# Expert loop of the mixture stage: order of the row-weight sums in the first tile step, and overlap of the second-to-last expert's own tile with its first further tile

A Trainium2 kernel in raw Bass, reviewed for correctness before it was run.

## The reference

~~~python
import math
import jax, jax.numpy as jnp
from jax import lax
import numpy as np
D_MODEL = 1024
BATCH = 1
SEQ = 512
DEPTH = 1
DEC_BATCH = 8
DEC_SEQ = 1
PAST_LEN = 4096
PAGE_SIZE = 128
D_MIX = D_MODEL
D_SSM = D_MIX // 2
D_GMLP = D_MIX - D_SSM
SSM_GROUP = 16
N_SSM_GROUPS = D_SSM // SSM_GROUP
SSM_STATE = 64
CHUNK = 128
N_GMLP_HEADS = 4
GMLP_HEAD = D_GMLP // N_GMLP_HEADS
N_EXPERT_GROUPS = 4
EXPERTS_PER_GROUP = 8
N_EXPERTS = N_EXPERT_GROUPS * EXPERTS_PER_GROUP
TOP_K_INNER = 2
D_EXPERT = D_MODEL // 2
D_IN = 2 * D_SSM + 2 * D_GMLP
EPS = 1e-6
DT_MIN = 1e-3
DT_MAX = 1e-1
kernel_name = 'hymba_s5_gmlp_hmoe_step'
def _rmsnorm(x, g):
    xf = x.astype(jnp.float32)
    y = xf * lax.rsqrt(jnp.mean(xf * xf, axis=-1, keepdims=True) + EPS) * g.astype(jnp.float32)
    return y.astype(x.dtype)
def _cplx_affine_combine(e1, e2):
    a1r, a1i, b1r, b1i = e1
    a2r, a2i, b2r, b2i = e2
    ar = a2r * a1r - a2i * a1i
    ai = a2r * a1i + a2i * a1r
    br = a2r * b1r - a2i * b1i + b2r
    bi = a2r * b1i + a2i * b1r + b2i
    return (ar, ai, br, bi)
def _ssm(xa, h0_re, h0_im, lam_re, lam_im, log_dt, b_re, b_im, c_re, c_im, d_skip):
    f32 = jnp.float32
    lam_re = lam_re.astype(f32)
    lam_im = lam_im.astype(f32)
    dt = jnp.exp(log_dt.astype(f32))[:, None]
    mag = jnp.exp(lam_re * dt)
    ang = lam_im * dt
    lb_re = mag * jnp.cos(ang)
    lb_im = mag * jnp.sin(ang)
    den = lam_re * lam_re + lam_im * lam_im
    nr = lb_re - 1.0
    ni = lb_im
    k_re = (nr * lam_re + ni * lam_im) / den
    k_im = (ni * lam_re - nr * lam_im) / den
    b_re = b_re.astype(f32)
    b_im = b_im.astype(f32)
    bb_re = k_re[:, :, None] * b_re - k_im[:, :, None] * b_im
    bb_im = k_re[:, :, None] * b_im + k_im[:, :, None] * b_re
    bu_re = jnp.einsum('nlgh,gph->nlgp', xa, bb_re)
    bu_im = jnp.einsum('nlgh,gph->nlgp', xa, bb_im)
    h0_re = h0_re.astype(f32)
    h0_im = h0_im.astype(f32)
    bu_re = bu_re.at[:, 0].add(lb_re * h0_re - lb_im * h0_im)
    bu_im = bu_im.at[:, 0].add(lb_re * h0_im + lb_im * h0_re)
    a_re = jnp.broadcast_to(lb_re, bu_re.shape)
    a_im = jnp.broadcast_to(lb_im, bu_im.shape)
    _, _, h_re, h_im = lax.associative_scan(_cplx_affine_combine, (a_re, a_im, bu_re, bu_im), axis=1)
    y = (jnp.einsum('nlgp,ghp->nlgh', h_re, c_re.astype(f32))
         - jnp.einsum('nlgp,ghp->nlgh', h_im, c_im.astype(f32))
         + d_skip.astype(f32) * xa)
    return y, h_re[:, -1], h_im[:, -1]
def _spatial_gate(v, w_s, b_s):
    n, l = v.shape[0], v.shape[1]
    n_chunks = -(-l // CHUNK)
    pad = n_chunks * CHUNK - l
    vp = jnp.pad(v, ((0, 0), (0, pad), (0, 0), (0, 0)))
    vp = vp.reshape(n, n_chunks, CHUNK, N_GMLP_HEADS, GMLP_HEAD)
    mask = jnp.tril(jnp.ones((CHUNK, CHUNK), dtype=bool))
    w = jnp.where(mask[None], w_s, jnp.zeros_like(w_s)).astype(v.dtype)
    s = jnp.einsum('hij,ncjhd->ncihd', w, vp) + jnp.transpose(b_s).astype(v.dtype)[None, None, :, :, None]
    return s.reshape(n, n_chunks * CHUNK, N_GMLP_HEADS, GMLP_HEAD)[:, :l]
def _moe(h, p):
    f32 = jnp.float32
    n, l, d = h.shape
    t = h.reshape(n * l, d)
    gl = (t @ p['w_router_group']).astype(f32) + p['b_router_group'].astype(f32)
    pg = jax.nn.softmax(gl, axis=-1)
    gi = jnp.argmax(gl, axis=-1)
    p_top = jnp.take_along_axis(pg, gi[:, None], axis=1)
    el = ((t @ p['w_router_expert']).astype(f32) + p['b_router_expert'].astype(f32))
    el = el.reshape(-1, N_EXPERT_GROUPS, EXPERTS_PER_GROUP)
    el_sel = jnp.take_along_axis(el, gi[:, None, None], axis=1)[:, 0]
    pe = jax.nn.softmax(el_sel, axis=-1)
    wv, wi = lax.top_k(pe, TOP_K_INNER)
    wv = wv / jnp.sum(wv, axis=-1, keepdims=True) * p_top
    eidx = gi[:, None] * EXPERTS_PER_GROUP + wi
    combine = jnp.einsum('tk,tke->te', wv, jax.nn.one_hot(eidx, N_EXPERTS, dtype=f32)).astype(t.dtype)
    out = jnp.zeros_like(t)
    for e in range(N_EXPERTS):
        a = t @ p['w_gate'][e]
        u = t @ p['w_up'][e]
        out = out + combine[:, e:e + 1] * ((jax.nn.silu(a) * u) @ p['w_down'][e])
    return out.reshape(n, l, d)
def _layer(x, h0_re, h0_im, p):
    n, l = x.shape[0], x.shape[1]
    dt = x.dtype
    hn = _rmsnorm(x, p['norm1_g'])
    z = hn @ p['w_in']
    xa, ga, ub, vb = jnp.split(z, [D_SSM, 2 * D_SSM, 2 * D_SSM + D_GMLP], axis=-1)
    xa_f = xa.astype(jnp.float32).reshape(n, l, N_SSM_GROUPS, SSM_GROUP)
    y_a, h_re, h_im = _ssm(xa_f, h0_re, h0_im, p['lam_re'], p['lam_im'], p['log_dt'],
                           p['ssm_b_re'], p['ssm_b_im'], p['ssm_c_re'], p['ssm_c_im'], p['ssm_d'])
    y_a = (jax.nn.gelu(y_a.reshape(n, l, D_SSM), approximate=False)
           * jax.nn.sigmoid(ga.astype(jnp.float32))).astype(dt)
    ub = jax.nn.gelu(ub, approximate=False)
    vb = jax.nn.gelu(vb, approximate=False).reshape(n, l, N_GMLP_HEADS, GMLP_HEAD)
    vb = _rmsnorm(vb, p['gmlp_norm_g'])
    s = _spatial_gate(vb, p['gmlp_w_s'], p['gmlp_b_s'])
    y_b = ub * s.reshape(n, l, D_GMLP)
    mix = jnp.concatenate([_rmsnorm(y_a, p['out_norm_ssm_g']), _rmsnorm(y_b, p['out_norm_gmlp_g'])], axis=-1)
    x = x + mix @ p['w_out']
    x = x + _moe(_rmsnorm(x, p['norm2_g']), p)
    return x, h_re, h_im, vb.reshape(n, l, D_GMLP)
def setup_inputs(seed: int = 0) -> dict:
    key = jax.random.key(seed)
    ks = jax.random.split(key, 32)
    f32 = jnp.float32
    nrm = lambda k, shape, scale: jax.random.normal(k, shape, f32) * scale
    n_idx = jnp.arange(SSM_STATE, dtype=f32)
    inp = {}
    inp['x_prompt'] = nrm(ks[0], (BATCH, SEQ, D_MODEL), 1.0)
    inp['x_sample'] = nrm(ks[1], (DEC_BATCH, DEC_SEQ, D_MODEL), 1.0)
    inp['state_ssm_re'] = nrm(ks[2], (DEPTH, DEC_BATCH, N_SSM_GROUPS, SSM_STATE), 0.5)
    inp['state_ssm_im'] = nrm(ks[3], (DEPTH, DEC_BATCH, N_SSM_GROUPS, SSM_STATE), 0.5)
    inp['norm1_g'] = 1.0 + nrm(ks[4], (DEPTH, D_MODEL), 0.01)
    inp['w_in'] = nrm(ks[5], (DEPTH, D_MODEL, D_IN), D_MODEL ** -0.5)
    inp['lam_re'] = -0.5 + nrm(ks[6], (DEPTH, N_SSM_GROUPS, SSM_STATE), 0.01)
    inp['lam_im'] = math.pi * n_idx + nrm(ks[7], (DEPTH, N_SSM_GROUPS, SSM_STATE), 0.01)
    inp['log_dt'] = jax.random.uniform(ks[8], (DEPTH, N_SSM_GROUPS), f32, math.log(DT_MIN), math.log(DT_MAX))
    inp['ssm_b_re'] = nrm(ks[9], (DEPTH, N_SSM_GROUPS, SSM_STATE, SSM_GROUP), (2 * SSM_GROUP) ** -0.5)
    inp['ssm_b_im'] = nrm(ks[10], (DEPTH, N_SSM_GROUPS, SSM_STATE, SSM_GROUP), (2 * SSM_GROUP) ** -0.5)
    inp['ssm_c_re'] = nrm(ks[11], (DEPTH, N_SSM_GROUPS, SSM_GROUP, SSM_STATE), (2 * SSM_STATE) ** -0.5)
    inp['ssm_c_im'] = nrm(ks[12], (DEPTH, N_SSM_GROUPS, SSM_GROUP, SSM_STATE), (2 * SSM_STATE) ** -0.5)
    inp['ssm_d'] = nrm(ks[13], (DEPTH, N_SSM_GROUPS, SSM_GROUP), 1.0)
    inp['gmlp_norm_g'] = 1.0 + nrm(ks[14], (DEPTH, N_GMLP_HEADS, GMLP_HEAD), 0.01)
    inp['gmlp_w_s'] = nrm(ks[15], (DEPTH, N_GMLP_HEADS, CHUNK, CHUNK), CHUNK ** -0.5)
    inp['gmlp_b_s'] = 1.0 + nrm(ks[16], (DEPTH, N_GMLP_HEADS, CHUNK), 0.1)
    inp['out_norm_ssm_g'] = 1.0 + nrm(ks[17], (DEPTH, D_SSM), 0.01)
    inp['out_norm_gmlp_g'] = 1.0 + nrm(ks[18], (DEPTH, D_GMLP), 0.01)
    inp['w_out'] = nrm(ks[19], (DEPTH, D_MIX, D_MODEL), D_MIX ** -0.5)
    inp['norm2_g'] = 1.0 + nrm(ks[20], (DEPTH, D_MODEL), 0.01)
    inp['w_router_group'] = nrm(ks[21], (DEPTH, D_MODEL, N_EXPERT_GROUPS), D_MODEL ** -0.5)
    inp['b_router_group'] = nrm(ks[22], (DEPTH, N_EXPERT_GROUPS), 0.01)
    inp['w_router_expert'] = nrm(ks[23], (DEPTH, D_MODEL, N_EXPERTS), D_MODEL ** -0.5)
    inp['b_router_expert'] = nrm(ks[24], (DEPTH, N_EXPERTS), 0.01)
    inp['w_gate'] = nrm(ks[25], (DEPTH, N_EXPERTS, D_MODEL, D_EXPERT), D_MODEL ** -0.5)
    inp['w_up'] = nrm(ks[26], (DEPTH, N_EXPERTS, D_MODEL, D_EXPERT), D_MODEL ** -0.5)
    inp['w_down'] = nrm(ks[27], (DEPTH, N_EXPERTS, D_EXPERT, D_MODEL), D_EXPERT ** -0.5)
    inp['final_norm_g'] = 1.0 + nrm(ks[28], (D_MODEL,), 0.01)
    return inp
def reference(x_prompt, x_sample, state_ssm_re, state_ssm_im, norm1_g, w_in, lam_re, lam_im, log_dt,
              ssm_b_re, ssm_b_im, ssm_c_re, ssm_c_im, ssm_d, gmlp_norm_g, gmlp_w_s, gmlp_b_s,
              out_norm_ssm_g, out_norm_gmlp_g, w_out, norm2_g, w_router_group, b_router_group,
              w_router_expert, b_router_expert, w_gate, w_up, w_down, final_norm_g):
    sdt = state_ssm_re.dtype
    xp = x_prompt
    xs = x_sample
    re_p, im_p, re_s, im_s, v_s = [], [], [], [], []
    zeros_state = jnp.zeros((x_prompt.shape[0], N_SSM_GROUPS, SSM_STATE), jnp.float32)
    for i in range(DEPTH):
        p = dict(norm1_g=norm1_g[i], w_in=w_in[i], lam_re=lam_re[i], lam_im=lam_im[i], log_dt=log_dt[i],
                 ssm_b_re=ssm_b_re[i], ssm_b_im=ssm_b_im[i], ssm_c_re=ssm_c_re[i], ssm_c_im=ssm_c_im[i],
                 ssm_d=ssm_d[i], gmlp_norm_g=gmlp_norm_g[i], gmlp_w_s=gmlp_w_s[i], gmlp_b_s=gmlp_b_s[i],
                 out_norm_ssm_g=out_norm_ssm_g[i], out_norm_gmlp_g=out_norm_gmlp_g[i], w_out=w_out[i],
                 norm2_g=norm2_g[i], w_router_group=w_router_group[i], b_router_group=b_router_group[i],
                 w_router_expert=w_router_expert[i], b_router_expert=b_router_expert[i],
                 w_gate=w_gate[i], w_up=w_up[i], w_down=w_down[i])
        xp, hr_p, hi_p, _ = _layer(xp, zeros_state, zeros_state, p)
        xs, hr_s, hi_s, vrows = _layer(xs, state_ssm_re[i], state_ssm_im[i], p)
        re_p.append(hr_p.astype(sdt))
        im_p.append(hi_p.astype(sdt))
        re_s.append(hr_s.astype(sdt))
        im_s.append(hi_s.astype(sdt))
        v_s.append(vrows)
    y_prompt = _rmsnorm(xp, final_norm_g)
    y_sample = _rmsnorm(xs, final_norm_g)
    return (y_prompt, y_sample, jnp.stack(re_p), jnp.stack(im_p), jnp.stack(re_s), jnp.stack(im_s), jnp.stack(v_s))
_drawn_inputs = setup_inputs
def setup_inputs(seed=0):
    import zlib
    import numpy as np
    out = dict(_drawn_inputs(seed))
    spreads = {}
    factors = {'norm1_g': 4.18,
     'lam_re': 4.241,
     'gmlp_norm_g': 5.839,
     'out_norm_ssm_g': 6.797,
     'out_norm_gmlp_g': 6.647,
     'norm2_g': 3.692,
     'b_router_group': 4.774,
     'b_router_expert': 5.1,
     'final_norm_g': 5.466}
    for name, (base, spread) in spreads.items():
        noise = np.random.default_rng([zlib.crc32(name.encode()), seed]).standard_normal(out[name].shape)
        drawn = base * np.exp(spread * noise) if base else spread * noise
        out[name] = __import__('jax').numpy.asarray(drawn.astype(out[name].dtype))
    for name, factor in factors.items():
        out[name] = (out[name] * factor).astype(out[name].dtype)
    return out
~~~

## The kernel before

This version passed the check below.

Parts that the change does not touch are left out, as marked.

~~~python
import itertools
import math
from contextlib import ExitStack
import concourse.bass as bass
from concourse import mybir
D = 1024
DS = 512
NP_, NS = 512, 8
NTOK = NP_ + NS
NT = 5
ROWS = [128, 128, 128, 128, NS]
KD = D // 128
NQ, NST = 16, 128
T = 4
NB = NP_ // T
UC = NB + 2 * NS
YC = NB + NS
HC = YC + 1
HALF = NTOK // 2
NH = 4
NG, EPG, NE = 4, 8, 32
DE = 512
C = 64
NX = 2 * NTOK // C
NSLOT, UNIT = 12, 4096
FRONT_SLOTS = 6
ARENA = FRONT_SLOTS * UNIT
LAST_SLOT = 49296
RING_BYTES = 2048
EPS = 1e-6
EMPTY = 2048
ROW = DE + 4
TWO_PI = 2.0 * math.pi
TWO_PI_IN, PI_IN = 6.283185, 3.1415925
MAGIC = 12582912.0
# ... lines 36 to 38 left out
BIG = 1e38
def build(nc, a, o):
    f32, i32, bf16 = mybir.dt.float32, mybir.dt.int32, mybir.dt.bfloat16
    ALU, ACT, AX = mybir.AluOpType, mybir.ActivationFunctionType, mybir.AxisListType
    ctx = ExitStack()
    with ctx:
        def sb(name, shape, dt=f32):
            return ctx.enter_context(nc.sbuf_tensor(name, shape, dt))
        def sem(name):
            return ctx.enter_context(nc.semaphore(name))
        x2_d = nc.dram_tensor("x2_d", (2 * NTOK, ROW), f32, kind="Internal").ap()
        y2_d = nc.dram_tensor("y2_d", (2 * NTOK, D), f32, kind="Internal").ap()
# ... lines 51 to 68 left out
        QT = at_word(0, NQ, 2, 160)
        MT = at_word(5120, NQ, 128)
        U = at_word(7168, NQ, UC)
        H = at_word(9472, 2, NQ, HC)
# ... lines 73 to 82 left out
        CT = at_word(17440, 2, NQ, 16)
        xTg = at_word(17952, KD, NTOK)
        PT = at_word(17952, NQ, 2, NST)
# ... lines 86 to 99 left out
        WT = at_word(47176, NH, 128)
# ... lines 101 to 152 left out
        LG = early(0, NT, 36)
# ... lines 154 to 210 left out
        WQ = D // 4
# ... lines 212 to 214 left out
        psA = ctx.enter_context(nc.psum_tensor("psA", [128, 4, 512], f32))
        psB = ctx.enter_context(nc.psum_tensor("psB", [128, 4, 512], f32))
# ... lines 217 to 258 left out
        ORDER = (0, 4, 1, 2, 3)
        LAST_PS = [psA[:, 0:2, :], psB[:, 0:2, :], psA[:, 2:4, :], psB[:, 2:4, :], psA[:, 0, 0:D // 4]]
        ROW_SUMS = psA[:, 1, 0:1]
        KEPT = 4
        PRIOR = {6: 2, 7: 3 + 1, 9: 3, 10: 2}
        PIECES = {0: ((0, 1), (1, 2), (2, 4)), 1: ((0, 2), (2, 4))}
        UNITS = [(0, 0), (0, 1)]
# ... lines 266 to 272 left out
        X_ROWS = [3, 2]
        IN_GROUP = [0, 1, 2, 2, 3, 3, 3, 3]
# ... lines 275 to 280 left out
        def xsrc(t):
            return (a["x_prompt"][0, t * 128:(t + 1) * 128, :] if t < 4
                    else a["x_sample"].rearrange("b l d -> (b l) d"))
        def u_copy(ql, e, half):
            ps = (psA, psB)[half]
            src = ps[32 * ql:32 * ql + 32, :, 0:256].rearrange("p (m h) (b j) -> p j m h b", h=2, j=T)[:, 3 - e]
            dst = U[32 * e:32 * e + 32, :, NS:NS + NB].rearrange("p (x l) (h b) -> p l x h b", l=4, h=2)[:, ql, 2 * half:2 * half + 2]
            return dst, src
        U_SAMPLE = {3: 0, 0: NS + NB}
        def u_sample(ql, e, half):
            at, ps = U_SAMPLE[e], (psA, psB)[half]
            src = ps[32 * ql:32 * ql + 32, :, 256:256 + NS].rearrange("p (m h) n -> p h m n", h=2)[:, 1]
# ... lines 293 to 303 left out
        def _(sp):
# ... lines 305 to 334 left out
            unit(7, (ring[7], a["w_out"][0]))
            def load_blocks(q, k0, k1):
                e, j = UNITS[q]
                s = q % NSLOT
# ... lines 339 to 387 left out
            def load_piece(q, n):
# ... lines 389 to 391 left out
                sp.dma_start(ring[s][:, 2 * DE * k0:2 * DE * k1],
                             (w_dn[e] if j == 2 else w_gu[2 * e + j])[:, 2 * DE * k0:2 * DE * k1]).then_inc(w_full[s], 16)
            sp.wait_ge(gu_part, 1)
            load_piece(NSLOT, 0)
# ... lines 396 to 400 left out
            load_piece(NSLOT + 1, 0)
            sp.wait_ge(gu_ps, 1)
            load_piece(NSLOT + 1, 1)
            for q in range(NSLOT + 2, 3 * NE):
# ... lines 405 to 407 left out
                elif j_old == 1:
                    sp.wait_ge(gu_ps, e_old + 1)
                else:
                    sp.wait_ge(dn_ps, e_old + 1)
                load(q)
            sp.wait_ge(dn_ps, NE - 3)
            sp.dma_start(gfb, a["final_norm_g"].unsqueeze(0).to_broadcast([128, D])).then_inc(rest_in, 16)
            sp.wait_ge(gu_ps, NE - 2)
            sp.wait_ge(tokens_rdy, 3)
            for k in range(4):
# ... lines 418 to 434 left out
        def _(act):
            A = nc.scalar.activation
# ... lines 437 to 601 left out
            act.wait_ge(cw3_rdy, 1)
            def further(x0, x1, other):
                with act.If(x0 < x1), act.Fori(x0, x1) as x:
                    act.wait_ge(xx_gu, x + 1)
                    A(xsg[64:128], other[0:64, 1, :], ACT.Silu, scale=xxg[0:64, DE:DE + 1]).then_inc(xx_sg, 1)
                    act.wait_ge(xx_hT, x + 1)
                    A(xhT, other[:, 2, 0:256].rearrange("p (k c) -> p k c", k=4), ACT.Copy).then_inc(xx_hTev, 1)
            def tile_step(s, u, before=True):
                ps, other = (psA, psB)[u], (psA, psB)[1 - u]
                x0 = act.value_load(xb[0:1, bass.ds(s, 1)], min_val=0, max_val=NX)
                x1 = act.value_load(xb[0:1, bass.ds(s + 1, 1)], min_val=0, max_val=NX)
                further(x0, x1, other)
                act.wait_ge(gu_ps, s + 1)
                if before:
                    act.wait_ge(h_done, s)
                A(sg[64:128], ps[0:64, 1, :], ACT.Silu, scale=root_of[0:64, u:u + 1]).then_inc(sg_rdy, 1)
                if before:
                    tail(s - 1, 1 - u)
# ... lines 620 to 632 left out
            further(x0, x1, psB)
            act.wait_ge(gu_ps, NE - 1)
            act.wait_ge(h_done, NE - 2)
            A(sg[64:128], psA[0:64, 1, :], ACT.Silu, scale=root_of[0:64, 0:1]).then_inc(sg_rdy, 1)
            further(x1, x2_, psA)
            act.wait_ge(hT_ps, NE - 1)
            A(hT[:, 0, :, :], psA[:, 2, 0:256].rearrange("p (k c) -> p k c", k=4), ACT.Copy).then_inc(hT_ev, 1)
            act.wait_ge(gu_ps, NE)
            act.wait_ge(h_done, NE - 1)
            A(sg[64:128], psB[0:64, 1, :], ACT.Silu, scale=root_of[0:64, 1:2]).then_inc(sg_rdy, 1)
            A(fx[:, 0:1], epsc[:, :], ACT.Sqrt)
            act.wait_ge(hT_ps, NE)
# ... lines 645 to 660 left out
        def _(dve):
            V = nc.vector
# ... lines 663 to 667 left out
            def tt(out, x, y, op):
                return V.tensor_tensor(out, x, y, op)
            def ts(out, x, s1, s2, op1, op2=None):
                return V.tensor_scalar(out, x, s1, s2, op1) if op2 is None else V.tensor_scalar(out, x, s1, s2, op1, op2)
            V.memset(epsc[:, :], EPS)
# ... lines 673 to 706 left out
            P = lambda r, e: Lp[:, r, :, e]
# ... lines 708 to 808 left out
            for w in range(4):
                q4 = slice(4 * w, 4 * w + 4)
                B = [T4[:, w % 2, k].rearrange("p (q b) -> p q b", q=4) for k in range(4)]
                F = [T4[:, w % 2, k] for k in range(4)]
# ... lines 813 to 972 left out
            def add_half(h):
                dve.wait_ge(o_ps, NT + h)
                half = x2[:, 3, 512 * h:512 * h + 512]
                tt(half, own[3][:, h, :], half, ALU.add).then_inc(o_ev, 1)
            dve.wait_ge(x_in[1], X_ROWS[1] * 16)
            add_half(0)
# ... lines 979 to 995 left out
            R = lambda j: rs[:, j, :]
            tt(ex[:, :, 0:NG], LG[:, :, 0:NG], R(0).unsqueeze(2).to_broadcast([128, NT, NG]), ALU.subtract)
            tt(ex[:, :, NG], m8[:, :, 1], m8[:, :, 0], ALU.subtract).then_inc(ex_in, 1)
            W = lambda ap: ap.rearrange("p t j -> p (t j)")
            xt, xs, d, one = (xrow[:, m, :] for m in range(4))
            V.memset(xb[0:1, 0:1], 0)
            dve.wait_ge(tot_ps, 1)
            link(V.tensor_scalar(xt, psB[:, 2, 0:NE], 1.0 / C, -(C / 2 + 0.5) / C, ALU.mult, ALU.add))
            link(V.tensor_scalar(xt, xt, MAGIC, None, ALU.add))
            link(V.tensor_scalar(xt, xt, -MAGIC, 0.0, ALU.add, ALU.max))
            link(V.tensor_tensor_scan(xs, one32, xt, 0.0, ALU.mult, ALU.add))
            V.tensor_copy(xb[0:1, 1:NE + 1], xs[0:1]).then_inc(xslot_rdy, 1)
            link(tt(d, xs, xt, ALU.subtract))
            over = xprod.rearrange("p a e -> p (a e)")[:, 0:2 * NT * 8].rearrange("p (a k) -> p a k", k=8)
            link(tt(over, W(Wp).unsqueeze(2).to_broadcast([128, 2 * NT, 8]), thr.unsqueeze(1).to_broadcast([128, 2 * NT, 8]), ALU.is_ge))
            link(V.tensor_reduce(W(Wq), over, AX.X, ALU.add))
            V.tensor_scalar(W(Wm), W(Wq), 0.5, None, ALU.is_lt)
            link(V.scalar_tensor_tensor(W(Wr), W(Wq), float(-C), W(Wp), ALU.mult, ALU.add))
            tt(row_oh.rearrange("p t j c -> p (t j) c"), rank_at.unsqueeze(1).to_broadcast([128, 2 * NT, C]),
               W(Wr).unsqueeze(2).to_broadcast([128, 2 * NT, C]), ALU.is_equal)
            link(tt(xprod, oh12.rearrange("p t j e -> p (t j) e"), d.unsqueeze(1).to_broadcast([128, 2 * NT, NE]), ALU.mult))
            first, tile = xtile[:, 0, :], xtile[:, 1, :]
            link(V.tensor_reduce(first, xprod, AX.X, ALU.add))
            link(tt(tile, first, W(Wq), ALU.add))
            link(V.scalar_tensor_tensor(tile, W(Wq), 1.0, tile, ALU.min, ALU.mult))
            link(V.tensor_scalar(tile, tile, -1.0, None, ALU.add))
            link(tt(xoh, iot[:, 0:NX + 1].unsqueeze(1).to_broadcast([128, 2 * NT, NX + 1]),
                    tile.unsqueeze(2).to_broadcast([128, 2 * NT, NX + 1]), ALU.is_equal))
            tt(xentry, xoh.unsqueeze(3).to_broadcast([128, 2 * NT, NX + 1, 2]),
               vals.rearrange("p t j w -> p (t j) w").unsqueeze(2).to_broadcast([128, 2 * NT, NX + 1, 2]), ALU.mult).then_inc(xslot_rdy, 1)
            def gated_by(out, silu, up, root):
                return V.scalar_tensor_tensor(out, up, root, silu, ALU.mult, ALU.mult)
            def turned_rows(out, ps):
                by_half = lambda v: v.rearrange("p (h j) c -> p h j c", h=2)
                return tt(by_half(out), ps.rearrange("p (j h c) -> p h j c", h=2, c=C),
                          by_half(g2.unsqueeze(2).to_broadcast([128, KD, C])), ALU.mult)
            def xT_copy(s, u):
                dve.wait_ge(xgT_ps, s + 1)
                V.tensor_copy(root_of[:, u:u + 1], xg[s % 4][:, DE:DE + 1])
                turned_rows(xgT if s < NE - 1 else xgT_last, (psA, psB)[u][:, 0, :]).then_inc(xgT_ev, 1)
            def further_xT(x, ps):
                dve.wait_ge(xtbl_rdy, 1)
                dve.wait_ge(xx_T, x + 1)
                turned_rows(xxgT, ps[:, 0, :]).then_inc(xx_Tev, 1)
            def further(x0, x1, ps, other, turned=False):
                with dve.If(x0 < x1), dve.Fori(x0, x1) as x:
                    if not turned:
                        further_xT(x, ps)
                    dve.wait_ge(xx_sg, x + 1)
                    gated_by(xhh[0:64], xsg[64:128], other[64:128, 1, :], xxg[64:128, DE:DE + 1]).then_inc(xx_h, 1)
                    dve.wait_ge(xx_dn, x + 1)
                    V.scalar_tensor_tensor(xyst, other[:, 0, :], cwx, xyst, ALU.mult, ALU.add).then_inc(xx_y, 1)
                    if turned:
                        with dve.If(x + 1 < x1):
                            further_xT(x + 1, ps)
            def rows_done(s):
# ... lines 1052 to 1054 left out
                V.scalar_tensor_tensor(yst[:, u, :], (psA, psB)[u][:, 3, :], cw_of[:, s:s + 1], xg[s % 4][:, 0:DE], ALU.mult, ALU.add).then_inc(y_cp, 1)
            def tile_step(s, done=True):
                u = s % 2
                ps, other = (psA, psB)[u], (psA, psB)[1 - u]
                x0 = dve.value_load(xb[0:1, s:s + 1], min_val=0, max_val=NX)
                x1 = dve.value_load(xb[0:1, s + 1:s + 2], min_val=0, max_val=NX)
                further(x0, x1, ps, other)
                dve.wait_ge(sg_rdy, s + 1)
                if s:
                    dve.wait_ge(hT_ps, s)
                gated_by(hh[0:64], sg[64:128], ps[64:128, 1, :], root_of[64:128, u:u + 1]).then_inc(h_done, 1)
                xT_copy(s + 1, 1 - u)
                if done:
                    rows_done(s - 1)
            def first_xT_copy():
                dve.wait_ge(xgT_ps, 1)
                for h, ready in enumerate((xgT_half, xgT_ev)):
                    if h:
                        V.tensor_copy(root_of[:, 0:1], xg[0][:, DE:DE + 1])
                    tt(xgT[:, 4 * h:4 * h + 4, :], psA[:, 0, :].rearrange("p (j h c) -> p h j c", h=2, c=C)[:, h],
                       g2[:, 4 * h:4 * h + 4].unsqueeze(2).to_broadcast([128, 4, C]), ALU.mult).then_inc(ready, 1)
            first_xT_copy()
            dve.wait_ge(xtbl_ps, 1)
            rows_of(tblx, psA[:, 3, 128:512], NX + 1).then_inc(xtbl_rdy, 1)
            dve.wait_ge(xtbl_rdy, 1)
            dve.wait_ge(ex_out, 1)
            link(V.tensor_reduce(R(1), ex[:, :, 0:NG], AX.X, ALU.add))
            link(V.reciprocal(R(2), R(1)))
            link(V.tensor_scalar(R(3), ex[:, :, NG], 1.0, None, ALU.add))
            link(V.reciprocal(R(3), R(3)))
            link(V.scalar_tensor_tensor(cw[:, 0, :], R(3), 2.0, R(2), ALU.mult, ALU.mult))
            link(tt(cw[:, 1, :], cw[:, 0, :], ex[:, :, NG], ALU.mult))
            link(V.tensor_copy(cw_left.rearrange("p (t j) -> p t j", j=2), cw.rearrange("p j t -> p t j")))
            for k in range(3):
                link(V.tensor_copy(cw_parts[:, k], cw_left))
                if k < 2:
                    link(V.tensor_copy(cw_back, cw_parts[:, k]))
                    link(tt(cw_left, cw_left, cw_back, ALU.subtract))
            link(tt(cw_own, cw_parts, W(Wm).unsqueeze(1).to_broadcast([128, 3, 2 * NT]), ALU.mult))
            by_part = lambda v, n: v.rearrange("p w k -> p k w").unsqueeze(2).to_broadcast([128, 2 * NT, n, 3])
            tt(cw_entry, oh12.rearrange("p t j e -> p (t j) e").unsqueeze(3).to_broadcast([128, 2 * NT, NE, 3]), by_part(cw_own, NE), ALU.mult)
            tt(cw_xentry, xoh.unsqueeze(3).to_broadcast([128, 2 * NT, NX + 1, 3]), by_part(cw_parts, NX + 1), ALU.mult).then_inc(cw3_rdy, 1)
            dve.wait_ge(cw_ps, 1)
            V.tensor_reduce(cw_all, psA[:, 3, 0:3 * (NE + NX + 1)].rearrange("p (e w) -> p e w", w=3), AX.X, ALU.add).then_inc(cw_rdy, 1)
            dve.wait_ge(cw_rdy, 1)
            V.memset(eps4, 4 * EPS)
            tile_step(0, done=False)
            tile_step(1, done=False)
            dve.wait_ge(zero_out, 32)
            dve.wait_ge(tokens_rdy, 1)
            link(V.tensor_copy(last_token, tbl[0:C, NE - 2:NE, 0]))
            def picks_of(k):
                return V.tensor_scalar(picks[64 * k:64 * k + 64, 0:NTOK], tokens, last_token[:, k:k + 1], None, ALU.is_equal)
            picks_of(0)
            picks_of(1).then_inc(picks_rdy, 1)
            dve.wait_ge(picks_rdy, 1)
            rows_done(0)
            tile_step(2)
            dve.wait_ge(tokens_rdy, 2)
            V.tensor_reduce(same_row, ident[:, :].rearrange("p (q r) -> p r q", q=4), AX.X, ALU.add).then_inc(picks_rdy, 1)
            for s in range(3, NE - 2):
                tile_step(s)
            xT_copy(NE - 1, 1)
            x0, x1, x2_ = (dve.value_load(xb[0:1, NE - 2 + k:NE - 1 + k], min_val=0, max_val=NX) for k in range(3))
            with dve.If(x0 < x1):
                further_xT(x0, psA)
            rows_done(NE - 3)
            further(x0, x1, psA, psB, turned=True)
            dve.wait_ge(sg_rdy, NE - 1)
            dve.wait_ge(hT_ps, NE - 2)
            gated_by(hh[0:64], sg[64:128], psA[64:128, 1, :], root_of[64:128, 0:1]).then_inc(h_done, 1)
            further(x1, x2_, psB, psA)
            dve.wait_ge(sg_rdy, NE)
            dve.wait_ge(hT_ps, NE - 1)
            gated_by(hh[0:64], sg[64:128], psB[64:128, 1, :], root_of[64:128, 1:2]).then_inc(h_done, 1)
            def keep_rows(s):
                u = s % 2
                dve.wait_ge(dn_ps, s + 1)
                for h in range(2):
                    at = slice(C * h, C * h + C)
# ... lines 1135 to 1164 left out
        def _(pool):
            G = nc.gpsimd
# ... lines 1167 to 1174 left out
            link(G.affine_select(out=ident[:, :], in_=ident[:, :], compare_op=ALU.not_equal, fill=1.0, base=0,
                                 pattern=[[-1, 128]], channel_multiplier=1))
            G.iota(idx, [[1, NB]], base=0, channel_multiplier=0, allow_small_or_imprecise_dtypes=True).then_inc(consts, 1)
            G.memset(ones_m, 1.0)
            G.memset(dec, 0.0)
# ... lines 1180 to 1203 left out
            G.affine_select(out=trib, in_=trib, compare_op=ALU.is_gt, fill=0.0, base=0,
                            pattern=[[1, 128]], channel_multiplier=-1)
            G.iota(iot, [[1, C]], base=0, channel_multiplier=0, allow_small_or_imprecise_dtypes=True).then_inc(iota_rdy, 1)
            pool.wait_ge(st_out, 16 * 5)
            pool.wait_ge(sum_rt, 2)
            at = rank_at.rearrange("p (g k i) -> p g k i", g=2, k=16)
            G.iota(at[:, :, :, 0], [[32, 2], [1, 16]], base=0, channel_multiplier=0, allow_small_or_imprecise_dtypes=True)
            G.iota(at[:, :, :, 1], [[32, 2], [-1, 16]], base=31, channel_multiplier=0, allow_small_or_imprecise_dtypes=True)
            for j in range(2):
                ins = G.iota(rowid[:, :, j], [[128, NT]], base=j * NTOK - EMPTY, channel_multiplier=1,
                             allow_small_or_imprecise_dtypes=True)
            ins.then_inc(vals_rdy, 1)
            pool.wait_ge(x2_out, 16 * (NT + 1))
            pool.wait_ge(root_out, 16 * NT)
            pool.wait_ge(tbl_rdy, 1)
            def gather(dst, rows_ap):
                return G.indirect_dma_start(out=dst, out_offset=None, in_=x2_d[:, :],
                                            in_offset=bass.IndirectOffsetOnAxis(ap=rows_ap, axis=0),
                                            bounds_check=2 * NTOK - 1, oob_is_err=False)
            def scatter(src, rows_ap):
                return G.indirect_dma_start(out=y2_d.rearrange("t (h n) -> (t h) n", h=2),
                                            out_offset=bass.IndirectOffsetOnAxis(ap=rows_ap, axis=0),
                                            in_=src, in_offset=None, bounds_check=4 * NTOK - 1, oob_is_err=False)
            def wait_before(signal, count):
                count = count if isinstance(count, int) else pool.to_reg(count)
# ... lines 1229 to 1235 left out
            def fetch_further(x):
# ... lines 1237 to 1242 left out
                gather(xxg, igx[:, 0:1]).then_inc(xx_in, 16)
            def further(x0, x1):
                with pool.If(x0 < x1), pool.Fori(x0, x1) as x:
                    wait_before(xx_y, x + 1)
                    scatter(xyst, igx[:, 1:2]).then_inc(xx_out, 16)
                    with pool.If(x + 1 < x1):
                        fetch_further(x + 1)
            def tile_step(s):
                x0, x1, x_next = (pool.value_load(xb[0:1, s + k:s + k + 1], min_val=0, max_val=NX) for k in range(3))
                further(x0, x1)
# ... lines 1253 to 1260 left out
            pool.wait_ge(lg_ps, NT)
            G.iota(tokens, [[2, NTOK]], base=0, channel_multiplier=0, allow_small_or_imprecise_dtypes=True).then_inc(tokens_rdy, 1)
            pool.wait_ge(zero_out, 32)
            pool.wait_ge(tokens_rdy, 1)
            pool.wait_ge(cw3_rdy, 1)
            fetch(3)
            pool.wait_ge(cw_rdy, 1)
            x_first = pool.value_load(xb[0:1, 1:2], min_val=0, max_val=NX)
            with pool.If(x_first > 0):
# ... lines 1270 to 1288 left out
        def _(pe):
            def mm(out, lhsT, rhs, start, stop):
                return nc.tensor.matmul(out, lhsT, rhs, start=start, stop=stop, skip_group_check=True)
            def tr(out, in_):
                p = in_.shape[0]
                b0 = in_.base_partition() if callable(in_.base_partition) else in_.base_partition
                return nc.tensor.transpose(out, in_, ident[b0:b0 + p, b0:b0 + p])
            def keep_busy(n, out=psB[:, 1, 0:128]):
                for k in range(n):
                    mm(out, ident[:, :], ident[:, :], True, True)
            pe.wait_ge(consts, 1)
            keep_busy(9)
            for k in range(KD):
                pe.wait_ge(xg_rdy, k + 1)
                if k == 7:
                    pe.wait_ge(consts, 2)
                    pe.wait_ge(diag_rdy, 1)
                    for t in range(4):
                        mm(psB[:, 0, 128 * t:128 * t + 128], ones_m, diag[:, t, :], True, True)
                    mm(psB[:, 1, 0:NS], ones_m[0:NS], diag[0:NS, 4, 0:NS], True, True).then_inc(rs_ps, 1)
                for t in range(4):
                    ins = mm(psA[:, t, :], xTg[:, k, 128 * t:128 * t + 128], as8(6)[:, k, :], k == 0, k == KD - 1)
# ... lines 1311 to 1315 left out
            ins.then_inc(vbp_ps, 1)
            def to_T(ps, b, w, m, halves, first=None):
                for k in range(KD):
                    if first:
# ... lines 1320 to 1323 left out
            BLOCKS, EVEN = ((0, 256), (256, NTOK)), ((0, HALF), (HALF, NTOK))
            pe.wait_ge(w_full[7], 16)
            for m in range(4):
# ... lines 1327 to 1330 left out
                if m == 3:
                    pe.wait_ge(z4_rdy, 1)
                to_T((psA, psB)[m // 2], 2 * (m % 2), as8(7), m, BLOCKS, hn_rdy if m == 0 else None).then_inc(xa_ps, 1)
            pe.wait_ge(ptst_rdy, 1)
            pe.wait_ge(ua_copied, 2)
# ... lines 1336 to 1387 left out
            def y_wave(ql):
# ... lines 1389 to 1394 left out
                for m in range(4):
# ... lines 1396 to 1398 left out
                    mm(out, QT[:, q, 0, 32:160], H[:, 0, q, 0:YC], False, False)
                    ins = mm(out, QT[:, q, 1, 32:160], H[:, 1, q, 0:YC], False, True)
                ins.then_inc(y_ps, 1)
            def sums(sq, ready):
                pe.wait_ge(ready, 5)
                for j in range(2):
                    ins = mm(psA[:, j, 0:HALF], ones_m, sq[:, 0, HALF * j:HALF * j + HALF], True, True)
                ins.then_inc(sum_ps, 1)
            y_wave(0)
# ... lines 1408 to 1453 left out
            def count_before(n, t):
# ... lines 1455 to 1457 left out
                for m in range(n):
                    b = ORDER[m]
                    mm(out, oneb[0:ROWS[b], 0:r], ohb[0:ROWS[b], b, :], m == 0, False)
                mm(out, trib[0:r, 0:r], ohb[0:r, t, :], n == 0, True).then_inc(pre_ps, 1)
            pe.wait_ge(w_full[6], 32)
            out_half(0, 1)
# ... lines 1464 to 1495 left out
            pe.wait_ge(slot_rdy, 2)
            count_before(2, 1)
            count_before(3, 2)
            out_half(3, 0, (1,)).then_inc(o_ps, 1)
            turn_half(0)
            turn_half(1)
            logits_half(0)
            logits_half(1)
            pe.wait_ge(slot_rdy, 4)
            for n, t in enumerate(ORDER[0:4]):
                table_rows(t, n == 0, False)
            keep_busy(6)
            count_before(4, 3)
            for n in range(NT):
                r = ROWS[n]
                ins = mm(psB[:, 2, 0:NE], oneb[0:r, :], ohb[0:r, n, :], n == 0, n == NT - 1)
            ins.then_inc(tot_ps, 1)
            keep_busy(2)
            pe.wait_ge(slot_rdy, NT)
            table_rows(3, False, True)
            pe.wait_ge(tbl_rdy, 1)
            def further_table():
                pe.wait_ge(xslot_rdy, 2)
                for n, (t, j) in enumerate(itertools.product(range(NT), range(2))):
                    r = ROWS[t]
                    for g in range(2):
                        ins = mm(psA[C * g:C * g + C, 3, 128:128 + 2 * (NX + 1)], row_oh[0:r, t, j, :],
                                 xentry[0:r, 2 * t + j].rearrange("p x w -> p (x w)"), n == 0, n == 2 * NT - 1)
                ins.then_inc(xtbl_ps, 1)
            def x_T(out, x):
                for j in range(4):
                    ins = tr(out[:, 128 * j:128 * j + 128], x[:, 128 * j:128 * j + 128])
                return ins
            def gate_up(out, xT, e, half=None, halfway=None):
                for k in range(KD):
                    if k == 4 and halfway:
                        halfway()
                    unit, count = place_of(e, k // 4)
                    if k % 4 == 0:
                        pe.wait_ge(w_full[unit], count)
                    w = as8(unit)
                    mm(out[0:64], xT[:, k, :], w[:, 2 * (k % 4), :], k == 0, k == KD - 1)
                    ins = mm(out[64:128], xT[:, k, :], w[:, 2 * (k % 4) + 1, :], k == 0, k == KD - 1)
                    if k == 3 and half:
                        ins.then_inc(half, 1)
                    if k in (0, 1, 5) and half and e == 0:
                        ins.then_inc(gu_part, 1)
                return ins
            def h_T(out, h):
                for k in range(4):
                    ins = tr(out[:, C * k:C * k + C], h[:, 128 * k:128 * k + 128])
                return ins
            def down(out, hT_, e):
                unit, count = place_of(e, 2)
                pe.wait_ge(w_full[unit], count)
                for k in range(4):
                    for h in range(2):
                        ins = mm(out[64 * h:64 * h + 64], hT_[:, k, :], as4(unit)[:, k, 512 * h:512 * h + 512], k == 0, k == 3)
                return ins
            def wait_before(signal, count):
                count = count if isinstance(count, int) else pe.to_reg(count)
                pe.wait_ge(slot_rdy, 1)
                pe.wait_ge(signal, count)
            def turn_further(x, ps):
                wait_before(xx_in, (x + 1) * 16)
                x_T(ps[:, 0, :], xxg).then_inc(xx_T, 1)
            def used_further(n):
                wait_before(xx_y, n)
            def further(x0, x1, ps, other, e, n_xT=0, n_h=0, turned=False, ahead=None):
                with ExitStack() as inside:
                    inside.enter_context(pe.If(x0 < x1))
                    if ahead:
                        ahead()
                    x = inside.enter_context(pe.Fori(x0, x1))
                    if not turned:
                        turn_further(x, ps)
                    pe.wait_ge(xx_Tev, x + 1)
                    if n_h:
                        pe.wait_ge(h_done, n_h)
                    gate_up(other[:, 1, :], xxgT, e).then_inc(xx_gu, 1)
                    if n_xT:
                        keep_busy(8, ps[:, 2, 0:128])
                    wait_before(xx_h, x + 1)
                    h_T(other[:, 2, :], xhh[0:64]).then_inc(xx_hT, 1)
                    pe.wait_ge(xx_hTev, x + 1)
                    if n_xT:
                        pe.wait_ge(xgT_ev, n_xT)
                    down(other[:, 0, :], xhT, e).then_inc(xx_dn, 1)
                    if turned:
                        with pe.If(x + 1 < x1):
                            used_further(x + 1)
                            turn_further(x + 1, ps)
                    else:
                        used_further(x + 1)
            def turn_rows(s):
                wait_before(xg_in[s % 4], (s // 4 + 1) * 16)
                x_T((psA, psB)[s % 2][:, 0, :], xg[s % 4]).then_inc(xgT_ps, 1)
            def bound(k):
                return pe.value_load(xb[0:1, k:k + 1], min_val=0, max_val=NX)
            def row_weights():
                pe.wait_ge(cw3_rdy, 1)
                for at, entries in ((0, cw_entry), (3 * NE, cw_xentry)):
                    for n, (t, j) in enumerate(itertools.product(range(NT), range(2))):
                        r = ROWS[t]
                        words = entries[0:r, 2 * t + j].rearrange("p e w -> p (e w)")
                        for g in range(2):
                            ins = mm(psA[C * g:C * g + C, 3, at:at + words.shape[-1]], row_oh[0:r, t, j, :], words, n == 0, n == 2 * NT - 1)
                ins.then_inc(cw_ps, 1)
            def tile_step(s, x0, x1, before=True, halfway=None):
                u = s % 2
                ps, other = (psA, psB)[u], (psA, psB)[1 - u]
                if s:
                    pe.wait_ge(xgT_ev, s + 1)
                else:
                    pe.wait_ge(xgT_half, 1)
                further(x0, x1, ps, other, s, n_h=s, ahead=None if s else row_weights)
                gate_up(ps[:, 1, :], xgT, s, half=gu_half, halfway=halfway).then_inc(gu_ps, 1)
                if before:
                    wait_before(h_done, s)
                    h_T(other[:, 2, :], hh[0:64]).then_inc(hT_ps, 1)
                else:
                    row_weights()
                turn_rows(s + 1)
                x_next = bound(s + 2)
                if before:
                    pe.wait_ge(hT_ev, s)
                    down(other[:, 3, :], hT[:, 1 - u], s - 1).then_inc(dn_ps, 1)
                return x1, x_next
            keep_busy(8)
            pe.wait_ge(xslot_rdy, 1)
            x0, x1 = bound(0), bound(1)
            keep_busy(5)
            pe.wait_ge(xg_in[0], 16)
            x_T(psA[:, 0, :], xg[0]).then_inc(xgT_ps, 1)
            further_table()
            x0, x1 = tile_step(0, x0, x1, before=False, halfway=lambda: pe.wait_ge(xgT_ev, 1))
            x0, x1 = tile_step(1, x0, x1)
            for s in range(2, NE - 2):
                x0, x1 = tile_step(s, x0, x1)
            pe.wait_ge(h_done, NE - 2)
            h_T(psB[:, 2, :], hh[0:64]).then_inc(hT_ps, 1)
            turn_rows(NE - 1)
            pe.wait_ge(xgT_ev, NE - 1)
            with pe.If(x0 < x1):
                turn_further(x0, psA)
            x2_ = bound(NE)
            pe.wait_ge(hT_ev, NE - 2)
            down(psB[:, 3, :], hT[:, 1], NE - 3).then_inc(dn_ps, 1)
            further(x0, x1, psA, psB, NE - 2, n_xT=NE, turned=True)
            gate_up(psA[:, 1, :], xgT, NE - 2).then_inc(gu_ps, 1)
            with pe.If(x0 < x1):
                used_further(x1)
            pe.wait_ge(xgT_ev, NE)
            further(x1, x2_, psB, psA, NE - 1, n_xT=NE, n_h=NE - 1)
            def held(bank):
                for h in range(2):
                    ins = mm(bank[:, 256 * h:256 * h + 256], as_bf16(ident[:, :])[:, 0:128], as_bf16(ident[:, :]), h == 0, True)
                return ins
            def turn_h():
                pe.wait_ge(h_done, NE - 1)
                h_T(psA[:, 2, :], hh[0:64]).then_inc(hT_ps, 1)
                held(psA[:, 0, :])
                held(psB[:, 0, :]).then_inc(f_ps, 1)
            gate_up(psB[:, 1, :], xgT_last, NE - 1, halfway=turn_h).then_inc(gu_ps, 1)
            pe.wait_ge(hT_ev, NE - 1)
            down(psA[:, 3, :], hT[:, 0], NE - 2).then_inc(dn_ps, 1)
            held(psA[:, 2, :]).then_inc(f_ps, 1)
            pe.wait_ge(h_done, NE)
            h_T(psB[:, 2, :], hh[0:64]).then_inc(hT_ps, 1)
            pe.wait_ge(hT_ev, NE)
            down(psB[:, 3, :], hT[:, 1], NE - 1).then_inc(dn_ps, 1)
            held(psB[:, 2, :]).then_inc(f_ps, 1)
            pe.wait_ge(picks_rdy, 2)
            pe.wait_ge(tokens_rdy, 2)
            for t in range(4):
                pe.wait_ge(f_acc, t + 1)
                for h in range(2):
                    if t == 0:
                        pe.wait_ge(y_last, 3 + h)
                    ins = mm(LAST_PS[t][:, h, :], picks[:, 128 * t:128 * t + 128], y_kept[:, 512 * h:512 * h + 512], False, True)
                ins.then_inc(f_ps, 1)
            pe.wait_ge(f_done, 1)
            for q in range(4):
                ins = mm(LAST_PS[4][32 * q:32 * q + 32], picks[:, NP_:NP_ + 32], y_kept[:, WQ * q:WQ * q + WQ], True, True)
            ins.then_inc(f_ps, 1)
            pe.wait_ge(f_sq, 5)
            for q in range(4):
                ins = mm(ROW_SUMS[32 * q:32 * q + 32], same_row, sumq, True, True)
            ins.then_inc(f_ps, 1)
_NAMES = ['x_prompt', 'x_sample', 'x_T', 'w_xa', 'w_ga', 'w_ub', 'w_vb', 'pack', 'b_T', 'c_T', 'ws_T', 'gmlp_norm_g',
          'gmlp_b_s', 'w_out', 'norm2_g', 'w_router', 'b_router_group', 'b_router_expert', 'w_gu', 'w_down', 'final_norm_g']
_OUTS = [(1, NP_, D), (NS, 1, D), (128, NQ), (128, NQ), (128, NS, NQ), (128, NS, NQ), (1, NS, 1, DS)]
def kernel(**inputs):
    import numpy as np
    import concourse.bacc as bacc
    from concourse.bass_utils import run_bass_kernel_spmd
    nc = bacc.Bacc("TRN2", target_bir_lowering=False, num_devices=1, dynamic_dma_scratch_size=RING_BYTES)
    arrays, args = {}, {}
    given = {name: np.asarray(v) for name, v in inputs.items()}
# ... lines 1695 to 1724 left out
    for name in _NAMES:
        v = np.ascontiguousarray(given[name])
        arrays[f"in_{name}"] = v
        args[name] = nc.dram_tensor(f"in_{name}", v.shape, mybir.dt.from_np(v.dtype), kind="ExternalInput").ap()
    outs = [nc.dram_tensor(f"out_{i}", s, mybir.dt.float32, kind="ExternalOutput").ap() for i, s in enumerate(_OUTS)]
# ... lines 1730 to 1736 left out
~~~

## The change

In the first tile step, the turn of the second tile's rows and its copy into `xgT` come ahead of the row-weight matmuls and their reduction. The weights are then computed exactly once, either ahead of expert 0's further tiles or after the turn when it has none. For expert `NE - 2`, the own gate/up matmuls are cut into groups of blocks and placed in the gaps where the first further tile waits for ScalarE and VectorE. These groups replace the dummy `keep_busy` matmuls, which are removed.

~~~diff
--- before.py
+++ after.py
@@ -1093,13 +1093,22 @@
             link(tt(cw_own, cw_parts, W(Wm).unsqueeze(1).to_broadcast([128, 3, 2 * NT]), ALU.mult))
             by_part = lambda v, n: v.rearrange("p w k -> p k w").unsqueeze(2).to_broadcast([128, 2 * NT, n, 3])
             tt(cw_entry, oh12.rearrange("p t j e -> p (t j) e").unsqueeze(3).to_broadcast([128, 2 * NT, NE, 3]), by_part(cw_own, NE), ALU.mult)
             tt(cw_xentry, xoh.unsqueeze(3).to_broadcast([128, 2 * NT, NX + 1, 3]), by_part(cw_parts, NX + 1), ALU.mult).then_inc(cw3_rdy, 1)
-            dve.wait_ge(cw_ps, 1)
-            V.tensor_reduce(cw_all, psA[:, 3, 0:3 * (NE + NX + 1)].rearrange("p (e w) -> p e w", w=3), AX.X, ALU.add).then_inc(cw_rdy, 1)
+            def all_weights():
+                dve.wait_ge(cw_ps, 1)
+                V.tensor_reduce(cw_all, psA[:, 3, 0:3 * (NE + NX + 1)].rearrange("p (e w) -> p e w", w=3), AX.X, ALU.add).then_inc(cw_rdy, 1)
+            x0, x1 = (dve.value_load(xb[0:1, k:k + 1], min_val=0, max_val=NX) for k in range(2))
+            with dve.If(x0 < x1):
+                all_weights()
+            further(x0, x1, psA, psB)
+            xT_copy(1, 1)
+            with dve.If(x1 < 1):
+                all_weights()
+            dve.wait_ge(sg_rdy, 1)
+            gated_by(hh[0:64], sg[64:128], psA[64:128, 1, :], root_of[64:128, 0:1]).then_inc(h_done, 1)
             dve.wait_ge(cw_rdy, 1)
             V.memset(eps4, 4 * EPS)
-            tile_step(0, done=False)
             tile_step(1, done=False)
             dve.wait_ge(zero_out, 32)
             dve.wait_ge(tokens_rdy, 1)
             link(V.tensor_copy(last_token, tbl[0:C, NE - 2:NE, 0]))
@@ -1525,14 +1534,14 @@
             def x_T(out, x):
                 for j in range(4):
                     ins = tr(out[:, 128 * j:128 * j + 128], x[:, 128 * j:128 * j + 128])
                 return ins
-            def gate_up(out, xT, e, half=None, halfway=None):
-                for k in range(KD):
+            def gate_up(out, xT, e, half=None, halfway=None, blocks=range(KD)):
+                for k in blocks:
                     if k == 4 and halfway:
                         halfway()
                     unit, count = place_of(e, k // 4)
-                    if k % 4 == 0:
+                    if k % 4 == 0 or k == blocks[0]:
                         pe.wait_ge(w_full[unit], count)
                     w = as8(unit)
                     mm(out[0:64], xT[:, k, :], w[:, 2 * (k % 4), :], k == 0, k == KD - 1)
                     ins = mm(out[64:128], xT[:, k, :], w[:, 2 * (k % 4) + 1, :], k == 0, k == KD - 1)
@@ -1572,10 +1581,8 @@
                     pe.wait_ge(xx_Tev, x + 1)
                     if n_h:
                         pe.wait_ge(h_done, n_h)
                     gate_up(other[:, 1, :], xxgT, e).then_inc(xx_gu, 1)
-                    if n_xT:
-                        keep_busy(8, ps[:, 2, 0:128])
                     wait_before(xx_h, x + 1)
                     h_T(other[:, 2, :], xhh[0:64]).then_inc(xx_hT, 1)
                     pe.wait_ge(xx_hTev, x + 1)
                     if n_xT:
@@ -1612,11 +1619,12 @@
                 gate_up(ps[:, 1, :], xgT, s, half=gu_half, halfway=halfway).then_inc(gu_ps, 1)
                 if before:
                     wait_before(h_done, s)
                     h_T(other[:, 2, :], hh[0:64]).then_inc(hT_ps, 1)
-                else:
-                    row_weights()
                 turn_rows(s + 1)
+                if not before:
+                    with pe.If(x1 < 1):
+                        row_weights()
                 x_next = bound(s + 2)
                 if before:
                     pe.wait_ge(hT_ev, s)
                     down(other[:, 3, :], hT[:, 1 - u], s - 1).then_inc(dn_ps, 1)
@@ -1640,12 +1648,31 @@
                 turn_further(x0, psA)
             x2_ = bound(NE)
             pe.wait_ge(hT_ev, NE - 2)
             down(psB[:, 3, :], hT[:, 1], NE - 3).then_inc(dn_ps, 1)
-            further(x0, x1, psA, psB, NE - 2, n_xT=NE, turned=True)
-            gate_up(psA[:, 1, :], xgT, NE - 2).then_inc(gu_ps, 1)
+            def own_blocks(k0, k1):
+                return gate_up(psA[:, 1, :], xgT, NE - 2, blocks=range(k0, k1))
+            def beside_own(x):
+                own_blocks(0, 4)
+                pe.wait_ge(xx_Tev, x + 1)
+                gate_up(psB[:, 1, :], xxgT, NE - 2).then_inc(xx_gu, 1)
+                own_blocks(4, 6)
+                wait_before(xx_h, x + 1)
+                h_T(psB[:, 2, :], xhh[0:64]).then_inc(xx_hT, 1)
+                own_blocks(6, 7)
+                pe.wait_ge(xx_hTev, x + 1)
+                pe.wait_ge(xgT_ev, NE)
+                down(psB[:, 0, :], xhT, NE - 2).then_inc(xx_dn, 1)
+                own_blocks(7, KD).then_inc(gu_ps, 1)
+                with pe.If(x + 1 < x1):
+                    used_further(x + 1)
+                    turn_further(x + 1, psA)
             with pe.If(x0 < x1):
+                beside_own(x0)
+                further(x0 + 1, x1, psA, psB, NE - 2, n_xT=NE, turned=True)
                 used_further(x1)
+            with pe.If(x1 <= x0):
+                own_blocks(0, KD).then_inc(gu_ps, 1)
             pe.wait_ge(xgT_ev, NE)
             further(x1, x2_, psB, psA, NE - 1, n_xT=NE, n_h=NE - 1)
             def held(bank):
                 for h in range(2):
~~~

## The check

The check is the build for the chip, then a run in the instruction-level simulator with its race detector on. The run must end, and the outputs must be finite and agree with the reference within bounds. The ways it can end:

A. it passes
B. a data race: two accesses to the same memory (SBUF, PSUM or DRAM) that nothing orders, a PSUM bank conflict among them
C. a semaphore race: a wait that different increments can meet, or an increment or clear that is not ordered with a wait and can change what the wait sees
D. deadlock or hang: instructions wait on each other for ever, whether the build finds the cycle, the simulator stops, or the run times out
E. NaN or inf turns up in an output or on the way
F. wrong values: finite, but they differ from the reference by more than the check allows
G. a read of memory that was never written or still holds another tile's data, or an access out of bounds
H. the build refuses the kernel: no space, an operand or instruction that the hardware rules do not allow, or a check of the builder such as low-precision accumulation
I. the chip stops the program with an error

## The review, before the run

**First step, pairing of branches.** `xb[0]` is zeroed, so `x0 < x1` and `x1 < 1` are complements for expert 0.
- With further tiles, PE runs `row_weights` through `ahead`, and VectorE runs `all_weights` in its first `If`.
- Without them, both run in the later `If`.
- Either way there is one `cw_ps` and one `cw_rdy` increment against waits of 1.

**First step, cycles.** Without further tiles:
- PE runs `gate_up(0)`, then `turn_rows(1)` (`xgT_ps` = 2), then `row_weights` (needs `cw3_rdy`).
- VectorE raises `cw3_rdy`, waits `xgT_ps` 2, then `cw_ps` 1. There is no cycle.
- `turn_rows(1)` needs `xg_in[1]`. Pool shows `fetch(3)` ahead of its `cw_rdy` wait, so `fetch(1)` should precede it too, though that line is not shown.

With further tiles, Pool needs `cw_rdy` before its first further fetch. VectorE gives it before entering `further`.

**`xgT` rewritten earlier.** `xT_copy(1, 1)` no longer follows `sg_rdy`. It waits for `xgT_ps` 2, set by a transpose that PE issues after all of `gate_up(0)`. The Trainium skill's TensorE page says matmuls complete in program order. The kernel already relies on this wherever only the last matmul of a group increments. Safe.

**psB bank 0.** `turn_rows(1)` can now run before `cw3_rdy`. After `xslot_rdy` 2, which `further_table` waits for, and up to `cw3_rdy`, VectorE's visible PSUM reads are in psA banks 0 and 3. Gathered rows also imply `x2_out`, `root_out` and `tbl_rdy`. Safe.

**psA bank 3.** The reduction reads it, and the next writer is `down(other[:, 3, :], ...)` in step 1. That comes after `h_done` 1, raised by a VectorE instruction later than the reduction. Safe.

**`hh`, `eps4`, `xb`.** `gated_by` still follows `all_weights` in both branches. The memset still follows `cw_rdy`. The earlier `value_load` of `xb` follows several `link` waits issued after the `xb` copy. Safe.

**Expert 30, banks.**
- Own blocks accumulate in psA bank 1.
- Between them PE writes psB banks 1, 2 and 0. Only after the group closes does it write psA bank 0.
- No other start flag touches psA bank 1, so the split group keeps its partial sums. `k == 0` starts it and `k == KD - 1` stops it in either branch.
- Meanwhile VectorE reads psA bank 0 and psB, and ScalarE reads psB banks 1 and 2. No bank is shared.
- The old contents of psA bank 1 were consumed by `h_done` 30. PE has waited for 30.
- `down(psB[:, 0, :], ...)` keeps `pe.wait_ge(xgT_ev, NE)` against `xT_copy(NE - 1, 1)`.

**Expert 30, counts for one further tile.** `xx_T`, `xx_Tev`, `xx_gu`, `xx_sg`, `xx_h`, `xx_hT`, `xx_hTev`, `xx_dn` and `xx_y` each rise once, in the order the other engines wait. `gu_ps` reaches 31 once, from either the `x0 < x1` or the `x1 <= x0` branch. ScalarE asks for it only after its further loop.

For two or more, `beside_own` turns `x0 + 1` after `used_further(x0 + 1)`, and `further(x0 + 1, x1, ...)` continues. VectorE's `turned` loop matches it.

**Weights.** `gu_ps` 31 now comes before any second further tile of expert 30 rereads its units. Unit loads replace only units up to q = 83, far from expert 30. The loads at the end of the SP program are partly hidden, but the one shown waits for `dn_ps` `NE - 3`, and the next wait shown is for `gu_ps` `NE - 2`. A conflict would also need more than 128 rows on that expert.

**Block ranges.** `k == blocks[0]` makes ranges that start at 6 and 7 wait on `w_full`. Both choose the second unit through `k // 4`.

**Builder.** `Fori` starting from `x0 + 1` and the `<=` comparison have no precedent in the shown code. Arithmetic on loaded values does: `further_xT(x0, psA)` waits on `x + 1`.

**Numerics.** The accumulation order within each group is unchanged. The removed `keep_busy` results were never read.

The least trusted place is `beside_own` with the earlier `gu_ps`, together with the hidden end of the SP program.

Chances: A 0.81, B 0.05, C 0.02, D 0.05, E 0.01, F 0.02, G 0.01, H 0.03, I 0.00

Forecast: A

## The result

The version passed the check. It also gave the right result on a Trainium2 chip.

## Which parts matter

Each of these was run through the same check:

- the change without its part at lines 1097 to 1101 (from `dve.wait_ge(cw_ps, 1)`) of the kernel before: passed the check
- the change without its part at lines 1644 to 1648 (from `further(x0, x1, psA, psB, NE - 2, n_xT=NE, turned=True)`) of the kernel before: passed the check

## Why

The change moves work on PE and VectorE. It holds because every moved instruction still has its old producer ahead of it, and every branch raises each count once.

**Weights of the first step.** `V.memset(xb[0:1, 0:1], 0)` makes `x0` zero for expert 0, so `x0 < x1` and `x1 < 1` are complements on both engines. PE runs `row_weights` once, through `ahead` or under `with pe.If(x1 < 1):`. VectorE runs `all_weights` once, under the matching `If`. So `cw_ps` and `cw_rdy` each rise once against waits of 1.

**Order within that step.** With no further tile, PE issues `gate_up`, `turn_rows(1)` and then `row_weights`. VectorE raises `cw3_rdy`, copies `xgT` on `xgT_ps` 2 and then waits for `cw_ps`. `row_weights` itself waits only for the earlier `cw3_rdy`, so no cycle closes between the two engines. The run with the VectorE part restored has VectorE wait for `cw_ps` before the copy, and it passed. PE's new order therefore does not depend on VectorE's new order.

A slip here would be to keep only the later `all_weights` (not run). Take an expert 0 with a further tile. VectorE's `further` would stand in code order ahead of the only increment of `cw_rdy`, waiting for `xx_T`. PE gives `xx_T` only after `xx_in`. Pool's `pool.wait_ge(cw_rdy, 1)` stands ahead of its `x_first` branch, where the first further fetch presumably lies (the body is not printed). The three would wait for one another.

**`xgT` written earlier.** `xT_copy(1, 1)` overwrites what `gate_up` of expert 0 reads. Its wait for `xgT_ps` 2 is met by a transpose that PE issues after that whole `gate_up`. Expert 0's further tiles have also ended by then, on both engines.

**The split group of expert 30.** `own_blocks` keeps `k == 0` and `k == KD - 1` as start and stop, so only block 0 starts the sum in psA bank 1. The matmuls placed between go to psB banks 1, 2 and 0. The Trainium skill's page "PSUM — Partial Sum Buffer" says a start flag clears written-bits in its own bank only, so the partial sums survive. Had each range started at its own first block, the earlier blocks would have been lost: finite but wrong values (not run).

**Banks beside that group.** PE has waited for `h_done` 30, which frees bank 1 of psA and psB, and for `hT_ev` 30, which frees psB bank 2. The write into psB bank 0 follows `pe.wait_ge(xgT_ev, NE)`, so `xT_copy(NE - 1, 1)` has read it. The next write into psA bank 0, `turn_further(x + 1, psA)`, comes after the group has closed.

**Counts.** `gu_ps` gets its 31st increment from `own_blocks(7, KD)` or from `own_blocks(0, KD)`, never from both. Without `with pe.If(x1 <= x0):` a taken further branch would bring it to 32 early. ScalarE's `act.wait_ge(gu_ps, NE)` could then pass before expert 31's own matmuls have all ended (not run).

**`keep_busy`.** No one read its results. The run with the old order of expert 30 put back, still without `keep_busy`, passed. The line stood inside the further-tile loop, so that run shows that the removal does not rest on the overlap only if it took a further tile of expert 30 or 31.

**Not settled.** Nothing printed says whether expert 0 or expert 30 had a further tile in the check. An average expert gets 1040 / 32 = 32.5 rows, and a tile holds 64. The further-tile branch of either expert may never have been taken. The end of the SP program is partly left out, so the earlier `gu_ps` 31 with two or more further tiles rests on the loads that are printed.

## On a chip

The version also gave the right result on a Trainium2 chip. What stays open is whether that run took the further-tile branches of experts 0 and 30, and whether the overlap saves time there: no timing is shown. This rests on the code and the stated result, with no skill page needed.

## The review in hindsight

The forecast was right. The step that decided it was pairing the branches of both engines, "`x0 < x1` and `x1 < 1` are complements for expert 0", and then counting `cw_ps`, `cw_rdy` and `gu_ps` in each branch. The second deciding step was "No other start flag touches psA bank 1", which closes the main danger of a split accumulation group.

The doubt about the builder is now settled: a `Fori` that starts from `x0 + 1` and the `<=` condition were accepted. The doubt about the hidden end of the SP program is not settled by any run shown.

Two small points can be added. The intent says the block groups "replace the dummy `keep_busy` matmuls". The removed line also stood in the further tiles of expert 31, since that call passes `n_xT=NE` too, and nothing takes its place there. The review's line on block ranges is true, but the wait it describes does no work here. For ranges starting at 6 and 7, PE has already waited on the same unit at `k` = 4, so that wait is redundant.

## What to carry to other kernels

When once-only work is put under two conditions on several engines, check that the conditions exclude each other and cover every case, and count each semaphore in each branch. When an accumulation group is split around other matmuls, check that only its first block carries the start flag and that no matmul between starts in, and no transpose between writes to, the same bank and quadrants. A pass says little of a branch taken only for certain data, so find out whether the inputs take it.
